# Deferred settling of the early expert blocks on the vector engine, with a new order of V blocks and an earlier first expert-input product in the hand-over from routing to expert outputs

A Trainium2 kernel in raw Bass, reviewed for correctness before it was run.

## The reference

~~~python
import math
import jax, jax.numpy as jnp
from jax import lax
import numpy as np
D_MODEL = 1024
BATCH = 1
SEQ = 256
DEPTH = 1
GRID_W = 64
WIN_H = 8
WIN_W = 16
NA_HEADS = 8
NA_HEAD_DIM = 64
NA_WIDTH = NA_HEADS * NA_HEAD_DIM
SG_GROUPS = 4
SG_GROUP_DIM = 128
SG_WIDTH = SG_GROUPS * SG_GROUP_DIM
SG_CHUNK = 128
IN_COLS = 3 * NA_WIDTH + 2 * SG_WIDTH + 2 * D_MODEL
PEER_HEADS = 8
PEER_N_KEYS = 128
PEER_N_EXPERTS = PEER_N_KEYS * PEER_N_KEYS
PEER_KEY_DIM = 256
PEER_HALF = PEER_KEY_DIM // 2
PEER_TOPK = 16
PEER_BLOCK = 128
DN_ALPHA = (2 * DEPTH) ** 0.25
DN_BETA = (8 * DEPTH) ** -0.25
LN_EPS = 1e-5
kernel_name = "hybrid_natten_sgu_peer_deepnorm"
def layer_norm(x, g, b):
    xf = x.astype(jnp.float32)
    mu = jnp.mean(xf, axis=-1, keepdims=True)
    xc = xf - mu
    var = jnp.mean(xc * xc, axis=-1, keepdims=True)
    y = xc * lax.rsqrt(var + LN_EPS)
    return (y * g.astype(jnp.float32) + b.astype(jnp.float32)).astype(x.dtype)
def neighbourhood_attention(q, k, v, rpb):
    b, s, h, dh = q.shape
    rows = s // GRID_W
    kh = min(WIN_H, rows)
    kw = WIN_W
    qg = q.reshape(b, rows, GRID_W, h, dh)
    kg = k.reshape(b, rows, GRID_W, h, dh)
    vg = v.reshape(b, rows, GRID_W, h, dh)
    cols = np.arange(GRID_W)
    col_start = np.clip(cols - kw // 2, 0, GRID_W - kw)
    col_idx = col_start[:, None] + np.arange(kw)[None, :]
    dc = col_idx - cols[:, None] + (WIN_W - 1)
    scale = dh ** -0.5
    def row_block(r):
        rs = jnp.clip(r - kh // 2, 0, rows - kh)
        q_r = lax.dynamic_index_in_dim(qg, r, axis=1, keepdims=False)
        k_r = lax.dynamic_slice_in_dim(kg, rs, kh, axis=1)[:, :, col_idx]
        v_r = lax.dynamic_slice_in_dim(vg, rs, kh, axis=1)[:, :, col_idx]
        dr = rs + jnp.arange(kh) - r + (WIN_H - 1)
        bias = rpb[:, dr[None, :, None], dc[:, None, :]]
        logits = jnp.einsum('bqhd,bkqwhd->bhqkw', q_r, k_r).astype(jnp.float32) * scale
        logits = logits + bias.astype(jnp.float32)[None]
        p = jax.nn.softmax(logits.reshape(b, h, GRID_W, kh * kw), axis=-1)
        p = p.reshape(b, h, GRID_W, kh, kw).astype(v.dtype)
        return jnp.einsum('bhqkw,bkqwhd->bqhd', p, v_r)
    out = lax.map(row_block, jnp.arange(rows))
    return out.transpose(1, 0, 2, 3, 4).reshape(b, s, h * dh)
def spatial_gating(u, v, norm_g, norm_b, w_s, b_s):
    b, s, _ = u.shape
    n = s // SG_CHUNK
    v = layer_norm(v, norm_g, norm_b)
    vc = v.reshape(b, n, SG_CHUNK, SG_GROUPS, SG_GROUP_DIM)
    mixed = jnp.einsum('gpq,bnqgc->bnpgc', w_s, vc) + b_s.T[None, None, :, :, None]
    return u * mixed.reshape(b, s, SG_WIDTH)
def peer_layer(x, wq, subkeys1, subkeys2, u_tab, v_tab):
    b, s, d = x.shape
    xb = x.reshape(b * s // PEER_BLOCK, PEER_BLOCK, d)
    def block(xt):
        q = (xt @ wq).reshape(PEER_BLOCK, PEER_HEADS, PEER_KEY_DIM)
        s1 = jnp.einsum('thd,nd->thn', q[..., :PEER_HALF], subkeys1).astype(jnp.float32)
        s2 = jnp.einsum('thd,nd->thn', q[..., PEER_HALF:], subkeys2).astype(jnp.float32)
        v1, i1 = lax.top_k(s1, PEER_TOPK)
        v2, i2 = lax.top_k(s2, PEER_TOPK)
        cand = (v1[..., :, None] + v2[..., None, :]).reshape(PEER_BLOCK, PEER_HEADS, PEER_TOPK * PEER_TOPK)
        vals, pos = lax.top_k(cand, PEER_TOPK)
        e1 = jnp.take_along_axis(i1, pos // PEER_TOPK, axis=-1)
        e2 = jnp.take_along_axis(i2, pos % PEER_TOPK, axis=-1)
        ids = e1 * PEER_N_KEYS + e2
        g = jax.nn.softmax(vals, axis=-1)
        a = jnp.einsum('td,thkd->thk', xt, u_tab[ids])
        hid = (jax.nn.gelu(a.astype(jnp.float32)) * g).astype(xt.dtype)
        return jnp.einsum('thk,thkd->td', hid, v_tab[ids])
    return lax.map(block, xb).reshape(b, s, d)
def setup_inputs(seed: int = 0) -> dict:
    key = jax.random.key(seed)
    ks = jax.random.split(key, 20)
    f32 = jnp.float32
    nrm = lambda k, shp, sc: jax.random.normal(k, shp, f32) * sc
    L = DEPTH
    return {
        "x": nrm(ks[0], (BATCH, SEQ, D_MODEL), 1.0),
        "w_in": nrm(ks[1], (L, D_MODEL, IN_COLS), D_MODEL ** -0.5),
        "na_rpb": nrm(ks[2], (L, NA_HEADS, 2 * WIN_H - 1, 2 * WIN_W - 1), 0.1),
        "sg_norm_g": 1.0 + nrm(ks[3], (L, SG_WIDTH), 0.02),
        "sg_norm_b": nrm(ks[4], (L, SG_WIDTH), 0.02),
        "sg_spatial_w": nrm(ks[5], (L, SG_GROUPS, SG_CHUNK, SG_CHUNK), SG_CHUNK ** -0.5),
        "sg_spatial_b": 1.0 + nrm(ks[6], (L, SG_GROUPS, SG_CHUNK), 0.02),
        "w_branch_na": nrm(ks[7], (L, NA_WIDTH, D_MODEL), NA_WIDTH ** -0.5),
        "w_branch_sg": nrm(ks[8], (L, SG_WIDTH, D_MODEL), SG_WIDTH ** -0.5),
        "w_out": nrm(ks[9], (L, D_MODEL, D_MODEL), DN_BETA * D_MODEL ** -0.5),
        "ln1_g": 1.0 + nrm(ks[10], (L, D_MODEL), 0.02),
        "ln1_b": nrm(ks[11], (L, D_MODEL), 0.02),
        "peer_wq": nrm(ks[12], (L, D_MODEL, PEER_HEADS * PEER_KEY_DIM), D_MODEL ** -0.5),
        "peer_subkeys1": nrm(ks[13], (L, PEER_N_KEYS, PEER_HALF), PEER_HALF ** -0.5),
        "peer_subkeys2": nrm(ks[14], (L, PEER_N_KEYS, PEER_HALF), PEER_HALF ** -0.5),
        "peer_u": nrm(ks[15], (L, PEER_N_EXPERTS, D_MODEL), D_MODEL ** -0.5),
        "peer_v": nrm(ks[16], (L, PEER_N_EXPERTS, D_MODEL), DN_BETA),
        "ln2_g": 1.0 + nrm(ks[17], (L, D_MODEL), 0.02),
        "ln2_b": nrm(ks[18], (L, D_MODEL), 0.02),
    }
def reference(x, w_in, na_rpb, sg_norm_g, sg_norm_b, sg_spatial_w, sg_spatial_b,
              w_branch_na, w_branch_sg, w_out, ln1_g, ln1_b, peer_wq, peer_subkeys1,
              peer_subkeys2, peer_u, peer_v, ln2_g, ln2_b):
    b, s, _ = x.shape
    splits = np.cumsum([NA_WIDTH, NA_WIDTH, NA_WIDTH, SG_WIDTH, SG_WIDTH, D_MODEL]).tolist()
    for l in range(DEPTH):
        proj = x @ w_in[l]
        q, k, v, su, sv, ga, gb = jnp.split(proj, splits, axis=-1)
        hd = (b, s, NA_HEADS, NA_HEAD_DIM)
        y_na = neighbourhood_attention(q.reshape(hd), k.reshape(hd), v.reshape(hd), na_rpb[l])
        y_sg = spatial_gating(jax.nn.gelu(su), jax.nn.gelu(sv), sg_norm_g[l], sg_norm_b[l],
                              sg_spatial_w[l], sg_spatial_b[l])
        merged = jax.nn.sigmoid(ga) * (y_na @ w_branch_na[l]) + jax.nn.sigmoid(gb) * (y_sg @ w_branch_sg[l])
        x = layer_norm(DN_ALPHA * x + merged @ w_out[l], ln1_g[l], ln1_b[l])
        y_peer = peer_layer(x, peer_wq[l], peer_subkeys1[l], peer_subkeys2[l], peer_u[l], peer_v[l])
        x = layer_norm(DN_ALPHA * x + y_peer, ln2_g[l], ln2_b[l])
    return x
_drawn_inputs = setup_inputs
def setup_inputs(seed=0):
    import zlib
    import numpy as np
    out = dict(_drawn_inputs(seed))
    spreads = {}
    factors = {'na_rpb': 2.869,
     'sg_norm_g': 3.716,
     'sg_norm_b': 3.712,
     'sg_spatial_b': 3.512,
     'ln2_g': 2.87,
     'ln2_b': 2.903}
    for name, (base, spread) in spreads.items():
        noise = np.random.default_rng([zlib.crc32(name.encode()), seed]).standard_normal(out[name].shape)
        drawn = base * np.exp(spread * noise) if base else spread * noise
        out[name] = __import__('jax').numpy.asarray(drawn.astype(out[name].dtype))
    for name, factor in factors.items():
        out[name] = (out[name] * factor).astype(out[name].dtype)
    return out
~~~

## The kernel before

This version passed the check below.

Parts that the change does not touch are left out, as marked.

~~~python
import math
import concourse.bass as bass
from concourse import mybir
F32 = mybir.dt.float32
F32R = mybir.dt.float32r
U32 = mybir.dt.uint32
ALU = mybir.AluOpType
ACT = mybir.ActivationFunctionType
AX_X = mybir.AxisListType.X
P = 128
D = 1024
T = 256
TB = T // P
KD = D // P
HEADS, DH = 8, 64
GRID_W, ROWS = 64, T // 64
WIN_H, WIN_W = 8, 16
RPB_W = 2 * WIN_W - 1
RPB_H = 2 * WIN_H - 1
W5 = 512
KW = W5 // P
GROUPS = 4
PH = 8
NK = 128
TOPK = 16
SLOTS = PH * TOPK
NEXP = NK * NK
ALPHA = 2.0 ** 0.25
EPS = 1e-5
LOWEST = -3.0e38
MASKED = -1.0e30
NB = NK
NPRE = 42
NDUR = 32
NEARLY = NPRE + NDUR
PARTS = 4
PT = T // PARTS
PB = NDUR // PARTS
CHUNKS = ["q", "k", "v", "ga0", "ga1", "gb0", "gb1", "sv", "su", "na", "sg", "o0", "o1", "w0", "w1", "w2", "w3"]
COL0 = {"q": 0, "k": W5, "v": 2 * W5, "su": 3 * W5, "sv": 4 * W5,
        "ga0": 5 * W5, "ga1": 6 * W5, "gb0": 7 * W5, "gb1": 8 * W5}
NHC = 2 * len(CHUNKS)
JOBS = []
# ... lines 44 to 48 left out
JOB = {n: j for j, (n, _) in enumerate(JOBS)}
JOB_OF_HC = {h: j for j, (_, hs) in enumerate(JOBS) for h in hs}
LAST_HC = {j: hs[-1] for j, (_, hs) in enumerate(JOBS)}
HC = {n: 2 * c for c, n in enumerate(CHUNKS)}
ATT0 = HC["ga0"]
PICKS_AT = {HC["w2"]: [0, 1], HC["w2"] + 1: [2, 3], HC["w3"]: [4, 5, 6], HC["w3"] + 1: [7, 8, 9]}
PICKED = 10
STEPS = 6 * PH - PICKED + 3 * 2 * TB
Q = 32
NQ = P // Q
def free(ap, *dims, start=0):
    return bass.AP(ap.tensor, ap.offset + start, [list(ap.ap[0]), *[list(d) for d in dims]])
def hybrid_block(nc, x, w_in, na_rpb, sg_norm_g, sg_norm_b, sg_spatial_w, sg_spatial_b, w_branch_na,
# ... lines 62 to 115 left out
    G = sb("G", [P, NK * T], 25 * K1)
# ... lines 117 to 147 left out
    ps = nc.psum_tensor("ps", [P, 8, 512], F32).__enter__()
    def acc(j):
        return ps[:, 2 * (j % 2):2 * (j % 2) + 2, :].rearrange("p a b -> p (a b)")
    names = ["x_in", "rpb_in", "ws_in", "bs_in", "sgn_in", "ln1_in", "sk_in", "ln2_in",
# ... lines 152 to 156 left out
             "act_hi_done", "act_lo_done", "key_scores", "sc_copied", "soft_in", "soft_exp", "route_done",
             "routeT_done", "routeT_copied", "onehots", "g_bank", "g_copied", "g_scaled", "settled_mult", "settled_copy",
             "u_in0", "u_in1", "v_in0", "v_in1", "u_read", "u_turned", "uT_hi_done", "uT_lo_done", "v_hi_done",
             "v_lo_done", "a_done", "act_done", "hid_done", "hid_m", "hid_h", "y_done", "z_done", "out_ready",
             "stored", "dve"]
    s = {n: nc.semaphore(n).__enter__() for n in names}
    class Chain:
# ... lines 164 to 169 left out
        def wait(self, n=None):
            self.eng.wait_ge(self.sem, self.n if n is None else n)
    u_dram = peer_u[0]
    v_dram = peer_v[0]
    def chunk_source(n):
        if n in COL0:
            return w_in[0, :, COL0[n]:COL0[n] + W5].rearrange("(p k) n -> p k n", p=P)
        if n in ("na", "sg"):
            w = w_branch_na if n == "na" else w_branch_sg
            return w[0].rearrange("(k p) n -> p k n", p=P)
        c = int(n[1]) * W5
        if n[0] == "w":
            return peer_wq[0, :, c:c + W5].rearrange("(p k) n -> p k n", p=P)
        return w_out[0, :, c:c + W5].rearrange("(k p) n -> p k n", p=P)
    def half_source(hc):
# ... lines 185 to 188 left out
        return raw.rearrange("p (k n) -> p k n", k=KD)[:, (hc % 2) * KW:(hc % 2 + 1) * KW, :]
    blocks = nc.Block()
    block = blocks.__enter__()
    @block.sync
    def _(sp):
        sp.dma_start(xres[:], x[0].rearrange("(b p) d -> p b d", p=P)).then_inc(s["x_in"], 16)
        for c, n in enumerate(CHUNKS):
            if c >= 2:
                sp.wait_ge(s["w_lo_done"], 2 * (c - 1))
            dst = w_raw[:, c % 2, :].rearrange("p (k n) -> p k n", k=KW if n in ("na", "sg") else KD)
            sp.dma_start(dst, chunk_source(n)).then_inc(s[f"w_in{c % 2}"], 16)
            if c == 0:
# ... lines 201 to 203 left out
            if c == 1:
                for h in range(HEADS):
                    for r in range(ROWS):
                        at = (h * RPB_H + WIN_H - ROWS + r) * RPB_W + WIN_W - GRID_W
                        src = bass.AP(na_rpb.tensor, na_rpb.offset + at,
                                      [[1, GRID_W], [RPB_W, ROWS], [1, GRID_W]])
                        b, p0 = r // 2, GRID_W * (r % 2)
                        dst = bias[p0:p0 + GRID_W, h, b, :].rearrange("p (r c) -> p r c", r=ROWS)
                        sp.dma_start(dst, src).then_inc(s["rpb_in"], 16)
                sp.dma_start(bsT, sg_spatial_b[0].rearrange("g p -> p g"),
                             allow_slow_non_contiguous=True).then_inc(s["bs_in"], 16)
                sp.dma_start(sgn_g[:], sg_norm_g[0:1, :].broadcast_to([P, W5])).then_inc(s["sgn_in"], 16)
                sp.dma_start(sgn_b[:], sg_norm_b[0:1, :].broadcast_to([P, W5])).then_inc(s["sgn_in"], 16)
                sp.dma_start(ln1g[:], ln1_g[0:1, :].broadcast_to([P, D])).then_inc(s["ln1_in"], 16)
                sp.dma_start(ln1b[:], ln1_b[0:1, :].broadcast_to([P, D])).then_inc(s["ln1_in"], 16)
        def load_u(b, slot):
            sp.dma_start(u_raw[:, slot, :], u_dram[bass.ds(b * P, P), :]).then_inc(s[f"u_in{slot}"], 16)
        def load_u_squares(b, slot):
            rows = u_dram[bass.ds(b * P, P), :].rearrange("(c i) (a m) -> a i c m", c=NQ, a=NQ)
            for a in range(NQ):
                sp.dma_start(u_raw[a * Q:(a + 1) * Q, slot, :].rearrange("p (c m) -> p c m", c=NQ), rows[a]) \
                    .then_inc(s[f"u_in{slot}"], 16)
        def load_v(b, slot):
            sp.dma_start(v_raw[:, slot, :], v_dram[bass.ds(b * P, P), :]).then_inc(s[f"v_in{slot}"], 16)
        sp.wait_ge(s["mrg_lo_done"], 2)
        for slot in range(2):
            load_u(NB - NPRE + slot, slot)
        with sp.Fori(1, NPRE // 2) as i:
            for slot in range(2):
                sp.wait_ge(s["u_read"], 2 * i + slot - 1)
                load_u(2 * i + (NB - NPRE + slot), slot)
        sp.wait_ge(s["a_done"], NPRE)
        for slot in range(2):
            load_v(NB - NEARLY + slot, slot)
        for part in range(PARTS):
            with sp.Fori(0, PB // 2) as i:
                for slot in range(2):
                    sp.wait_ge(s["u_read"], 2 * i + (NPRE + PB * part + slot - 1))
                    load_u(2 * i + (NB - NPRE - PB * (part + 1) + slot), slot)
        sp.wait_ge(s["u_read"], NEARLY - 1)
        load_u(0, 0)
        sp.wait_ge(s["u_read"], NEARLY)
        load_u_squares(1, 1)
        with sp.Fori(1, NEARLY // 2) as i:
            for slot in range(2):
                sp.wait_ge(s["v_lo_done"], 4 * i + (2 * slot - 2))
                load_v(2 * i + (NB - NEARLY + slot), slot)
        for slot in range(2):
            if slot == 0:
                sp.wait_ge(s["u_read"], NEARLY + 1)
            else:
                sp.wait_ge(s["u_turned"], 1)
            load_u_squares(2 + slot, slot)
            sp.wait_ge(s["v_lo_done"], 2 * (NEARLY + slot - 1))
            load_v(slot, slot)
        with sp.Fori(1, (NB - NEARLY) // 2 - 1) as i:
            for slot in range(2):
                sp.wait_ge(s["u_turned"], 2 * i + slot)
                load_u_squares(2 * i + (2 + slot), slot)
                sp.wait_ge(s["v_lo_done"], 4 * i + 2 * (NEARLY + slot - 1))
                load_v(2 * i + slot, slot)
        for slot in range(2):
            sp.wait_ge(s["v_lo_done"], 2 * (NB + slot - 3))
            load_v(NB - NEARLY - 2 + slot, slot)
        sp.wait_ge(s["hid_h"], NB)
        sp.dma_start(ln2g[:], ln2_g[0:1, :].broadcast_to([P, D])).then_inc(s["ln2_in"], 16)
        sp.dma_start(ln2b[:], ln2_b[0:1, :].broadcast_to([P, D])).then_inc(s["ln2_in"], 16)
        for b in range(TB):
            sp.wait_ge(s["out_ready"], b + 1)
            sp.dma_start(out[0, b * P:(b + 1) * P, :], xres[:, b, :]).then_inc(s["stored"], 16)
        sp.wait_ge(s["stored"], 16 * TB)
    @block.gpsimd
    def _(pool):
# ... lines 277 to 281 left out
        pool.iota(iota[:], [[1, P]], base=0, channel_multiplier=0,
                  allow_small_or_imprecise_dtypes=True).then_inc(s["ident_ready"], 1)
        pool.wait_ge(s["ident_ready"], 2)
        pool.memset(eps, EPS).then_inc(s["ident_ready"], 1)
# ... lines 286 to 306 left out
    def _(act):
# ... lines 308 to 320 left out
        def evacuate(j):
# ... lines 322 to 331 left out
            elif name in ("sv", "su"):
                dst = sv_sb if name == "sv" else su_sb
                free_acc(act.activation(dst[:].rearrange("p a b -> p (a b)"), a, ACT.Gelu_apprx_tanh), j)
            elif name in ("w0", "w1", "w2", "w3"):
                i = int(name[1])
                if i >= 2:
                    act.wait_ge(s["key_scores"], i - 1)
# ... lines 339 to 367 left out
        for hc in range(NHC + 2):
# ... lines 369 to 374 left out
            for j in range(len(JOBS)):
                if LAST_HC[j] == hc - 1 and not JOBS[j][0].startswith(("na", "sg", "o")):
                    evacuate(j)
            h = hc - ATT0 - 1
            if 0 <= h < HEADS:
                attention_exp(h)
            if 0 <= h - 2 < HEADS:
                copy_probT(h - 2)
            if h - 4 >= 1 and (h - 4) % 2 == 1 and h - 4 < HEADS:
                yna_split((h - 4) // 2)
            if hc == HC["sv"] + 2:
# ... lines 386 to 394 left out
            if hc == HC["w0"]:
                sqrt_var(1, TB)
                split_act(1, 6)
            if HC["w0"] + 3 <= hc and (hc - HC["w0"] - 3) % 2 == 0 and (hc - HC["w0"] - 3) // 2 < 4:
                copy_scores((hc - HC["w0"] - 3) // 2)
        def round_uT(n, banks, dst):
# ... lines 401 to 403 left out
        def pre_slot(k):
            return uT3_hi[:] if k % 3 == 2 else uT_hi[:, k % 3]
        def pre_six(i, last):
            for k in range(6):
                if not (last and k >= 4):
                    round_uT(6 * i + k + 2, 6 - 4 * (k % 2), pre_slot(k + 2))
                act.wait_ge(s["a_done"], 6 * i + k + 1)
                act.activation(G[:, bass.ds((6 * i + (NB - NPRE + k)) * T, T)], ps[:, k % 2, 0:T],
                               ACT.Gelu_apprx_tanh).then_inc(s["act_done"], 1)
        round_uT(0, 6, pre_slot(0))
        round_uT(1, 2, pre_slot(1))
        with act.Fori(0, NPRE // 6 - 1) as i:
            pre_six(i, False)
        pre_six(NPRE // 6 - 1, True)
        act.wait_ge(s["soft_in"], 1)
        act.activation(gw[:].rearrange("p a b -> p (a b)"), gw[:].rearrange("p a b -> p (a b)"), ACT.Exp) \
            .then_inc(s["soft_exp"], 1)
        act.wait_ge(s["routeT_done"], 1)
        for n, dst in enumerate((e1T, e2T, gT)):
            act.activation(dst[:], ps[:, 4 + n, 0:T], ACT.Copy).then_inc(s["routeT_copied"], 1)
        G3 = G[:].rearrange("p (e t) -> p e t", t=T)
        def during(part, i, slot):
            h = PB * part + 2 * i + slot
            n = NPRE + h
            todo = NB - NPRE - PB * part
            round_uT(n + 1, 6, uT_hi[:, 1 - slot])
            act.wait_ge(s["a_done"], n + 1)
            act.activation(early[:].rearrange("p a b -> p (a b)")[:, bass.ds((2 * i + slot) * T, T)],
                           ps[:, 4 + slot, 0:T], ACT.Gelu_apprx_tanh).then_inc(s["act_done"], 1)
            for q in range(2):
                act.wait_ge(s["g_bank"], 2 * h + q + 1)
                act.activation(G3[:, 0:todo, bass.ds(8 * h + 4 * q, 4)],
                               ps[:, 2 * slot + q, :].rearrange("p (t e) -> p e t", t=4)[:, 0:todo, :], ACT.Copy) \
                    .then_inc(s["g_copied"], 1)
        round_uT(NPRE, 6, uT_hi[:, 0])
        for part in range(PARTS):
            if part:
                act.wait_ge(s["settled_mult"], part)
            with act.Fori(0, PB // 2) as i:
                for slot in range(2):
                    during(part, i, slot)
            top = NB - NPRE - PB * part
            if part < PARTS - 1:
                act.wait_ge(s["act_done"], NPRE + PB * (part + 1))
                act.activation(G3[:, top - PB:top, PT * (part + 1):T], early[:, :, PT * (part + 1):T], ACT.Copy) \
                    .then_inc(s["settled_copy"], 1)
                act.wait_ge(s["settled_copy"], part + 1)
        def round_v(slot, landed):
            act.wait_ge(s[f"v_in{slot}"], landed)
            for d in range(2):
                act.activation(v_hi[:, slot, d * 512:(d + 1) * 512], v_raw[:, slot, d * 512:(d + 1) * 512],
                               ACT.Copy).then_inc(s["v_hi_done"], 1)
        def round_turned(n, slot):
            act.wait_ge(s["u_turned"], n - NEARLY)
            act.activation(uT_hi[:, slot].rearrange("p a b -> p (a b)"),
                           uT_raw[:, slot].rearrange("p a b -> p (a b)"), ACT.Copy).then_inc(s["uT_hi_done"], 1)
        act.wait_ge(s["settled_mult"], PARTS)
        round_turned(NEARLY + 1, 1)
        for slot in range(2):
            round_v(slot, 16)
        with act.Fori(1, NEARLY // 2) as i:
            for slot in range(2):
                act.wait_ge(s["y_done"], 2 * i + slot - 1)
                round_v(slot, 16 * i + 16)
        act.wait_ge(s["y_done"], NEARLY - 1)
        round_v(0, 16 * (NEARLY // 2) + 16)
        def pair(i, head, tail):
            for slot in range(2):
                n = 2 * i + slot
                act.wait_ge(s["a_done"], n + 1)
                if not head:
                    act.wait_ge(s["hid_done"], n - 1)
                act.activation(act_e[:, slot, :], ps[:, 4 + slot, 0:T], ACT.Gelu_apprx_tanh) \
                    .then_inc(s["act_done"], 1)
                if not tail:
                    round_turned(n + 2, slot)
                if tail and slot == 1:
                    continue
                act.wait_ge(s["y_done"], n)
                round_v(1 - slot, 16 * i + 16 if slot == 0 else 16 * i + 32)
        pair(NEARLY // 2, True, False)
        with act.Fori(NEARLY // 2 + 1, NB // 2 - 1) as i:
            pair(i, False, False)
        pair(NB // 2 - 1, False, True)
        sqrt_var(2, TB)
    @block.vector
    def _(dve):
        ch = Chain(dve, s["dve"])
        def split_act(first_tp, first_hi):
            for g in range(4):
# ... lines 494 to 496 left out
                dve.tensor_tensor(dst, ps[:, 4 + g, :], hi, ALU.subtract).then_inc(s["act_lo_done"], 1)
        def layer_norm(n, src, width, g, b, dst, done, gb_in, blocks=TB):
            parts = width // 512
            ch.wait()
            for t in range(blocks):
                for q in range(parts):
                    ch.step(dve.bn_stats(stats[:, 12 * t + 6 * q:12 * t + 6 * q + 6],
                                         src[:, t, 512 * q:512 * q + 512]))
            for t in range(blocks):
                ch.wait()
                dve.bn_aggr(mv[:, 2 * t:2 * t + 2], stats[:, 12 * t:12 * t + 6 * parts]) \
# ... lines 508 to 511 left out
            dve.wait_ge(gb_in, 32)
            for t in range(blocks):
                ch.step(dve.tensor_scalar(dst[:, t, :], src[:, t, :], mv[:, 2 * t:2 * t + 1],
                                          rstd[:, t:t + 1], ALU.subtract, ALU.mult))
                ch.wait()
                ch.step(dve.tensor_tensor(dst[:, t, :], dst[:, t, :], g[:], ALU.mult))
                ch.wait()
                dve.tensor_tensor(dst[:, t, :], dst[:, t, :], b[:], ALU.add).then_inc(done, 1)
        split_act(0, 0)
        def logits(h):
# ... lines 522 to 525 left out
            dve.scalar_tensor_tensor(prob[:, h % 2], ps[:, 4, :].rearrange("p (b k) -> p b k", b=TB), DH ** -0.5,
                                     free(bias[:, h, 0, :], (T, TB), (-1, T), start=T - 1),
                                     ALU.mult, ALU.add).then_inc(s["logit_done"], 1)
            dve.wait_ge(s["logit_done"], h + 1)
            m = rmax[:, 2 * (h % 2):2 * (h % 2) + 2]
            ch.step(dve.tensor_reduce(m, prob[:, h % 2], AX_X, ALU.max))
            ch.wait()
            dve.tensor_scalar(m, m, -1.0, None, ALU.mult).then_inc(s["max_done"], 1)
        def normalise(h):
            dve.wait_ge(s["exp_done"], 2 * h + 2)
# ... lines 536 to 538 left out
            for b in range(TB):
                dve.tensor_scalar(prob[:, h % 2, b, :], prob[:, h % 2, b, :], r[:, b:b + 1], None,
                                  ALU.mult).then_inc(s["prob_ready"], 1)
        def yna_split(pair):
            dve.wait_ge(s["yna_hi_done"], pair + 1)
            dve.tensor_tensor(yna_lo[:, pair, :], ps[:, 6, 0:T], yna_hi[:, pair, :].bitcast(F32),
                              ALU.subtract).then_inc(s["yna_lo_done"], 1)
        def gate_spatial():
            dve.wait_ge(s["bs_in"], 16)
            dve.wait_ge(s["acc_free%d" % (JOB["su"] % 2)], JOB["su"] // 2 + 1)
            for b in range(TB):
                dve.wait_ge(s["mix_done"], b + 1)
                for g in range(GROUPS):
                    dve.scalar_tensor_tensor(ysg[:, b, g * P:(g + 1) * P], ps[:, 6 + b, g * P:(g + 1) * P],
                                             bsT[:, g:g + 1], su_sb[:, b, g * P:(g + 1) * P],
                                             ALU.add, ALU.mult).then_inc(s["ysg_done"], 1)
        def ysg_split():
            for b in range(2):
# ... lines 557 to 560 left out
        def merge(j):
# ... lines 562 to 571 left out
            else:
# ... lines 573 to 578 left out
                dve.scalar_tensor_tensor(mrg_lo[:, 4 * i:4 * i + 4, :].rearrange("p a b -> p (a b)"),
                                         ga, 0.5, hi, ALU.mult, ALU.subtract).then_inc(s["mrg_lo_done"], 1)
        def residual(i):
            j = JOB["o0"] + i
            dve.wait_ge(s["w_used"], LAST_HC[j] + 1)
            cols = xres[:, :, i * W5:(i + 1) * W5]
            dve.scalar_tensor_tensor(cols, cols, ALPHA, acc(j).rearrange("p (b n) -> p b n", b=TB),
                                     ALU.mult, ALU.add).then_inc(s[f"acc_free{j % 2}"], 1)
        def top16(vals, idx, src, spare):
            ch.step(dve.max(vals[:, 0:8], src))
# ... lines 589 to 610 left out
        def rest_uT(n, banks, hi, lo):
            dve.wait_ge(s["uT_hi_done"], n + 1)
            dve.tensor_tensor(lo.rearrange("p a b -> p (a b)"), ps[:, banks:banks + 2, :].rearrange("p a b -> p (a b)"),
                              hi.rearrange("p a b -> p (a b)").bitcast(F32), ALU.subtract) \
                .then_inc(s["uT_lo_done"], 1)
        def pre_split(step):
            for n in range(step * NPRE // STEPS, (step + 1) * NPRE // STEPS):
                rest_uT(n, 6 - 4 * (n % 2), *pre_slots(n))
        for hc in range(NHC + 2):
# ... lines 620 to 632 left out
            if 0 <= h - 1 < HEADS:
                normalise(h - 1)
            if h - 4 >= 1 and (h - 4) % 2 == 1 and h - 4 < HEADS:
                yna_split((h - 4) // 2)
            if hc == HC["sv"] + 2:
# ... lines 638 to 671 left out
        for t in range(TB):
            for f, dst in enumerate((e1f, e2f)):
# ... lines 674 to 679 left out
                ch.wait()
                ch.step(dve.tensor_tensor(e, e, keys, ALU.mult))
                pre_split(step + 1)
                ch.wait()
# ... lines 684 to 686 left out
        dve.wait_ge(s["soft_exp"], 1)
        ch.step(dve.tensor_reduce(gsum, gwr, AX_X, ALU.add))
        ch.wait()
        ch.step(dve.reciprocal(ginv, gsum))
        ch.wait()
        dve.tensor_tensor(gwr, gwr, free(ginv, (1, TB * PH), (0, TOPK)), ALU.mult) \
            .then_inc(s["route_done"], 1)
        dve.wait_ge(s["routeT_copied"], 3)
        G3 = G[:].rearrange("p (e t) -> p e t", t=T)
        def scale_four(group, bank, part):
            dve.wait_ge(s["g_copied"], group + 1)
            first = NB - NPRE - PB * part
            cells = G3[:, first:NB, bass.ds(4 * group, 4)]
            dve.tensor_tensor(cells, ps[:, bank, :].rearrange("p (t e) -> p e t", t=4)[:, first:NB, :], cells,
                              ALU.mult).then_inc(s["g_scaled"], 1)
        def onehots_four(group, q, first):
            if not first:
                dve.wait_ge(s["g_bank"], group - 1)
            dve.tensor_tensor(onehot2[:, 4 * q:4 * q + 4, :], free(iota[:, 0:1], (0, 4), (1, NK)),
                              e2T[:, bass.ds(4 * group, 4)].unsqueeze(2).broadcast_to([P, 4, NK]), ALU.is_equal)
            for k in range(4):
                ins = dve.tensor_scalar(onehot1g[:, 4 * q + k, :], iota[:], e1T[:, bass.ds(4 * group + k, 1)],
                                        gT[:, bass.ds(4 * group + k, 1)], ALU.is_equal, ALU.mult)
            ins.then_inc(s["onehots"], 1)
        def during(part, i, slot, head):
            h = PB * part + 2 * i + slot
            for q in range(2):
                onehots_four(2 * h + q, q, head)
            rest_uT(NPRE + h + 1, 6, uT_hi[:, 1 - slot], uT_lo[:, 1 - slot])
            for q in range(2):
                if not (head or (isinstance(i, int) and i == 0 and slot == 0)):
                    scale_four(2 * h + q - 2, 2 * (1 - slot) + q, part)
        rest_uT(NPRE, 6, uT_hi[:, 0], uT_lo[:, 0])
        for part in range(PARTS):
            for slot in range(2):
                during(part, 0, slot, part == 0 and slot == 0)
            with dve.Fori(1, PB // 2) as i:
                for slot in range(2):
                    during(part, i, slot, False)
            for q in range(2):
                scale_four(2 * (PB * (part + 1) - 1) + q, 2 + q, part)
            top = NB - NPRE - PB * part
            dve.wait_ge(s["act_done"], NPRE + PB * (part + 1))
            cells = G3[:, top - PB:top, 0:PT * (part + 1)]
            dve.tensor_tensor(cells, cells, early[:, :, 0:PT * (part + 1)], ALU.mult) \
                .then_inc(s["settled_mult"], 1)
            dve.wait_ge(s["settled_mult"], part + 1)
            if part < PARTS - 1:
                dve.wait_ge(s["settled_copy"], part + 1)
        def rest_v(n, slot):
            for d in range(2):
                dve.wait_ge(s["v_hi_done"], 2 * n + d + 1)
                dve.tensor_tensor(v_lo[:, slot, d * 512:(d + 1) * 512], v_raw[:, slot, d * 512:(d + 1) * 512],
                                  v_hi[:, slot, d * 512:(d + 1) * 512].bitcast(F32),
                                  ALU.subtract).then_inc(s["v_lo_done"], 1)
        def split_hidden(n, slot, hidden, head):
            if not head:
                dve.wait_ge(s["y_done"], n - 1)
            dve.tensor_copy(hid_hi[:, slot, :], hidden).then_inc(s["hid_h"], 1)
            dve.wait_ge(s["hid_h"], n + 1)
            dve.tensor_tensor(hid_lo[:, slot, :], hidden, hid_hi[:, slot, :].bitcast(F32),
                              ALU.subtract).then_inc(s["hid_done"], 1)
        def turn(landed, slot):
            dve.wait_ge(s[f"u_in{slot}"], landed)
            dve.transpose(uT_raw[:, slot].rearrange("p k (c i) -> p c k i", c=NQ),
                          u_raw[:, slot, :].rearrange("p (c j k) -> p c k j", c=NQ, k=KD)).then_inc(s["u_turned"], 1)
        def rest_turned(n, slot):
            dve.wait_ge(s["uT_hi_done"], n + 1)
            dve.tensor_tensor(uT_lo[:, slot].rearrange("p a b -> p (a b)"),
                              uT_raw[:, slot].rearrange("p a b -> p (a b)"),
                              uT_hi[:, slot].rearrange("p a b -> p (a b)").bitcast(F32), ALU.subtract) \
                .then_inc(s["uT_lo_done"], 1)
        turn(16 * (NEARLY // 2 + NQ), 1)
        for slot in range(2):
            split_hidden(slot, slot, G[:, (NB - NEARLY + slot) * T:(NB - NEARLY + slot + 1) * T], True)
            rest_v(slot, slot)
        rest_turned(NEARLY + 1, 1)
        with dve.Fori(1, NEARLY // 2) as i:
            for slot in range(2):
                split_hidden(2 * i + slot, slot, G[:, bass.ds((2 * i + (NB - NEARLY + slot)) * T, T)], False)
                rest_v(2 * i + slot, slot)
        def pair(j, tail):
            for slot in range(2):
                n = 2 * j + (NEARLY + slot)
                dve.wait_ge(s["act_done"], n + 1)
                dve.tensor_tensor(act_e[:, slot, :], act_e[:, slot, :], G[:, bass.ds((2 * j + slot) * T, T)], ALU.mult) \
                    .then_inc(s["hid_m"], 1)
                dve.wait_ge(s["hid_m"], n - NEARLY + 1)
                split_hidden(n, slot, act_e[:, slot, :], False)
                if not tail:
                    before = NEARLY // 2 + (1 if slot == 0 else 0)
                    turn(16 * NQ * j + (16 * before + 16 * NQ * (1 + slot)), slot)
                rest_v(n, slot)
                if not tail:
                    rest_turned(n + 2, slot)
        with dve.Fori(0, (NB - NEARLY) // 2 - 1) as j:
            pair(j, False)
        pair((NB - NEARLY) // 2 - 1, True)
        dve.wait_ge(s["y_done"], NB)
        for t in range(TB):
            ch.step(dve.scalar_tensor_tensor(xres[:, t, :], xres[:, t, :], ALPHA,
                                             ps[:, 2 * t:2 * t + 2, :].rearrange("p a b -> p (a b)"),
                                             ALU.mult, ALU.add))
        layer_norm(2, xres, D, ln2g, ln2b, xres, s["out_ready"], s["ln2_in"])
    @block.tensor
    def _(pe):
# ... lines 793 to 816 left out
        def scores(h):
            pe.wait_ge(s["acc_free1"], 1)
            if h == 0:
                pe.wait_ge(s["tp_copied"], 2)
            else:
                pe.wait_ge(s["logit_done"], h)
            p0 = DH * (h % 2)
            for b in range(TB):
                ins = pe.matmul(ps[:, 4, b * T:(b + 1) * T], qT[p0:p0 + DH, h // 2, b * P:(b + 1) * P],
                                kT[p0:p0 + DH, h // 2, :], start=True, stop=True)
            ins.then_inc(s["score_done"], 1)
        def transpose_probs(h):
# ... lines 829 to 836 left out
        def times_v(h):
            pe.wait_ge(s["probT_copied"], h + 1)
            pe.wait_ge(s["acc_free0"], 2)
            if h >= 2 and h % 2 == 0:
                pe.wait_ge(s["yna_lo_done"], h // 2)
            p0 = DH * (h % 2)
# ... lines 843 to 846 left out
        def mix():
            pe.wait_ge(s["yna_lo_done"], HEADS // 2)
            for b in range(TB):
                pe.wait_ge(s["sgln_done"], b + 1)
                for g in range(GROUPS):
                    ins = pe.matmul(ps[:, 6 + b, g * P:(g + 1) * P], wsT[:, g, :], sv_sb[:, b, g * P:(g + 1) * P],
                                    start=True, stop=True)
                ins.then_inc(s["mix_done"], 1)
        def transpose_ysg():
# ... lines 856 to 879 left out
        for hc in range(NHC + 2):
# ... lines 881 to 935 left out
            if hc == HC["o1"] + 1:
# ... lines 937 to 941 left out
                transpose_rows((s["x1_ready"], TB), free_bank)
            if hc >= HC["w0"] + 2 and (hc - HC["w0"] - 2) % 2 == 0 and (hc - HC["w0"] - 2) // 2 < 4:
                key_scores((hc - HC["w0"] - 2) // 2)
        def transpose_u(landed, slot, banks):
# ... lines 946 to 949 left out
            ins.then_inc(s["u_read"], 1)
        def expert_inputs(hi, lo, bank):
            for k in range(KD):
                for part in range(3):
                    ins = pe.matmul(ps[:, bank, 0:T], (hi, hi, lo)[part][:, k, :],
                                    (act_hi, act_lo, act_hi)[part][:, k, :],
                                    start=(k == 0 and part == 0), stop=(k == KD - 1 and part == 2))
            ins.then_inc(s["a_done"], 1)
        def pre_slots(k):
            return (uT3_hi[:], uT3_lo[:]) if k % 3 == 2 else (uT_hi[:, k % 3], uT_lo[:, k % 3])
        def pre_six(i, head, last):
            for k in range(6):
                n = 6 * i + k
                pe.wait_ge(s["uT_lo_done"], n + 1)
                if not (last and k >= 4):
                    transpose_u(48 * i + 16 * ((k + 2) // 2 + 1), k % 2, 6 - 4 * (k % 2))
                if not (head and k < 2):
                    pe.wait_ge(s["act_done"], n - 1)
                expert_inputs(*pre_slots(k), k % 2)
        pe.wait_ge(s["sc_copied"], 4)
        transpose_u(16, 0, 6)
        transpose_u(16, 1, 2)
        pre_six(0, True, False)
        with pe.Fori(1, NPRE // 6 - 1) as i:
            pre_six(i, False, False)
        pre_six(NPRE // 6 - 1, False, True)
        pe.wait_ge(s["act_done"], NPRE)
        pe.wait_ge(s["route_done"], 1)
        for n, src in enumerate((e1f, e2f, gw)):
            for t in range(TB):
                ins = pe.transpose(ps[:, 4 + n, t * P:(t + 1) * P], src[:, t, :], ident[:])
        ins.then_inc(s["routeT_done"], 1)
        def during(part, i, slot, head):
            h = PB * part + 2 * i + slot
            n = NPRE + h
            pe.wait_ge(s["uT_lo_done"], n + 1)
            transpose_u(8 * (NPRE + PB * part) + 16 * i + 16 + 16 * slot, 1 - slot, 6)
            pe.wait_ge(s["act_done"], n - 1)
            expert_inputs(uT_hi[:, slot], uT_lo[:, slot], 4 + slot)
            for q in range(2):
                pe.wait_ge(s["onehots"], 2 * h + q + 1)
                if not head:
                    pe.wait_ge(s["g_copied"], 2 * h + q - 3)
                    pe.wait_ge(s["g_scaled"], 2 * h + q - 3)
                for k in range(4):
                    ins = pe.matmul(ps[:, 2 * slot + q, k * NK:(k + 1) * NK], onehot2[:, 4 * q + k, :],
                                    onehot1g[:, 4 * q + k, :], start=True, stop=True)
                ins.then_inc(s["g_bank"], 1)
        pe.wait_ge(s["routeT_copied"], 3)
        transpose_u(8 * NPRE + 16, 0, 6)
        for part in range(PARTS):
            if part == 0:
                for slot in range(2):
                    during(0, 0, slot, True)
            with pe.Fori(1 if part == 0 else 0, PB // 2) as i:
                for slot in range(2):
                    during(part, i, slot, False)
        def expert_outputs(slot, opens, closes):
            for t in range(TB):
                for part in range(3):
                    h = (hid_hi, hid_lo, hid_hi)[part][:, slot, t * P:(t + 1) * P]
                    v = (v_hi, v_hi, v_lo)[part]
                    for d in range(2):
                        ins = pe.matmul(ps[:, 2 * t + d, :], h, v[:, slot, d * 512:(d + 1) * 512],
                                        start=(opens and part == 0), stop=(closes and part == 2),
                                        skip_group_check=True)
            ins.then_inc(s["y_done"], 1)
        pe.wait_ge(s["g_copied"], T // 4)
        pe.wait_ge(s["g_scaled"], T // 4)
        def outputs_of(n, slot, opens, closes):
            pe.wait_ge(s["hid_done"], n + 1)
            pe.wait_ge(s["v_lo_done"], 2 * n + 2)
            expert_outputs(slot, opens, closes)
        outputs_of(0, 0, True, False)
        outputs_of(1, 1, False, False)
        with pe.Fori(1, NEARLY // 2) as i:
            for slot in range(2):
                outputs_of(2 * i + slot, slot, False, False)
        def pair(i, head):
            for slot in range(2):
                n = 2 * i + slot
                pe.wait_ge(s["uT_lo_done"], n + 1)
                if not head:
                    pe.wait_ge(s["act_done"], n - 1)
                expert_inputs(uT_hi[:, slot], uT_lo[:, slot], 4 + slot)
                if not (head and slot == 0):
                    outputs_of(n - 1, 1 - slot, False, False)
        pair(NEARLY // 2, True)
        with pe.Fori(NEARLY // 2 + 1, NB // 2) as i:
            pair(i, False)
        outputs_of(NB - 1, 1, False, True)
    blocks.__exit__(None, None, None)
_INS = ["x", "w_in", "na_rpb", "sg_norm_g", "sg_norm_b", "sg_spatial_w", "sg_spatial_b", "w_branch_na",
        "w_branch_sg", "w_out", "ln1_g", "ln1_b", "peer_wq", "peer_subkeys1", "peer_subkeys2", "peer_u",
        "peer_v", "ln2_g", "ln2_b"]
_OUTS = [((1, T, D), "float32")]
def kernel(**inputs):
    import numpy as _np
    import concourse.bacc as _bacc
    from concourse import mybir as _mybir
    from concourse.bass_utils import run_bass_kernel_spmd as _run
    nc = _bacc.Bacc("TRN2", target_bir_lowering=False, num_devices=1)
    arrays, args = {}, []
    for name in _INS:
        a = inputs[name]
        if name == "na_rpb":
            a = _np.asarray(a)[:, :, ::-1, ::-1]
        a = _np.ascontiguousarray(a)
        arrays[f"in_{name}_dram"] = a
        args.append(nc.dram_tensor(f"in_{name}_dram", a.shape, _mybir.dt.from_np(a.dtype), kind="ExternalInput").ap())
    for i, (shape, dtype) in enumerate(_OUTS):
        dt = _mybir.dt.from_np(_np.dtype(dtype))
        args.append(nc.dram_tensor(f"out_{i}_dram", shape, dt, kind="ExternalOutput").ap())
# ... lines 1063 to 1067 left out
~~~

## The change

The change removes stalls at the ends of the four routing parts and at the hand-over to the output phase. Each part's settle multiply moves into the first step of the next part, after that step's one-hots are issued, so PE is fed while VectorE settles. The output phase now begins with the 42 pre blocks, which need no settling. The last settle is split in two halves so that ScalarE can round each V slot as soon as its half is free, and PE computes the inputs of index n = 74 (table block 0) before it waits for the routing weights.

~~~diff
--- before.py
+++ after.py
@@ -233,9 +233,9 @@
                 sp.wait_ge(s["u_read"], 2 * i + slot - 1)
                 load_u(2 * i + (NB - NPRE + slot), slot)
         sp.wait_ge(s["a_done"], NPRE)
         for slot in range(2):
-            load_v(NB - NEARLY + slot, slot)
+            load_v(NB - NPRE + slot, slot)
         for part in range(PARTS):
             with sp.Fori(0, PB // 2) as i:
                 for slot in range(2):
                     sp.wait_ge(s["u_read"], 2 * i + (NPRE + PB * part + slot - 1))
@@ -243,11 +243,15 @@
         sp.wait_ge(s["u_read"], NEARLY - 1)
         load_u(0, 0)
         sp.wait_ge(s["u_read"], NEARLY)
         load_u_squares(1, 1)
-        with sp.Fori(1, NEARLY // 2) as i:
+        with sp.Fori(1, NPRE // 2) as i:
             for slot in range(2):
                 sp.wait_ge(s["v_lo_done"], 4 * i + (2 * slot - 2))
+                load_v(2 * i + (NB - NPRE + slot), slot)
+        with sp.Fori(0, NDUR // 2) as i:
+            for slot in range(2):
+                sp.wait_ge(s["v_lo_done"], 4 * i + (2 * NPRE + 2 * slot - 2))
                 load_v(2 * i + (NB - NEARLY + slot), slot)
         for slot in range(2):
             if slot == 0:
                 sp.wait_ge(s["u_read"], NEARLY + 1)
@@ -456,12 +460,12 @@
         def round_turned(n, slot):
             act.wait_ge(s["u_turned"], n - NEARLY)
             act.activation(uT_hi[:, slot].rearrange("p a b -> p (a b)"),
                            uT_raw[:, slot].rearrange("p a b -> p (a b)"), ACT.Copy).then_inc(s["uT_hi_done"], 1)
-        act.wait_ge(s["settled_mult"], PARTS)
+        for slot in range(2):
+            act.wait_ge(s["settled_mult"], PARTS + slot)
+            round_v(slot, 16)
         round_turned(NEARLY + 1, 1)
-        for slot in range(2):
-            round_v(slot, 16)
         with act.Fori(1, NEARLY // 2) as i:
             for slot in range(2):
                 act.wait_ge(s["y_done"], 2 * i + slot - 1)
                 round_v(slot, 16 * i + 16)
@@ -707,33 +711,38 @@
             for k in range(4):
                 ins = dve.tensor_scalar(onehot1g[:, 4 * q + k, :], iota[:], e1T[:, bass.ds(4 * group + k, 1)],
                                         gT[:, bass.ds(4 * group + k, 1)], ALU.is_equal, ALU.mult)
             ins.then_inc(s["onehots"], 1)
+        def settle(part, b0, blocks):
+            first = NB - NPRE - PB * (part + 1) + b0
+            cells = G3[:, first:first + blocks, 0:PT * (part + 1)]
+            dve.tensor_tensor(cells, cells, early[:, b0:b0 + blocks, 0:PT * (part + 1)], ALU.mult) \
+                .then_inc(s["settled_mult"], 1)
         def during(part, i, slot, head):
             h = PB * part + 2 * i + slot
+            begins = isinstance(i, int) and slot == 0
             for q in range(2):
                 onehots_four(2 * h + q, q, head)
+            if begins and part:
+                dve.wait_ge(s["act_done"], NPRE + PB * part)
+                dve.wait_ge(s["g_copied"], 2 * PB * part)
+                settle(part - 1, 0, PB)
             rest_uT(NPRE + h + 1, 6, uT_hi[:, 1 - slot], uT_lo[:, 1 - slot])
             for q in range(2):
-                if not (head or (isinstance(i, int) and i == 0 and slot == 0)):
-                    scale_four(2 * h + q - 2, 2 * (1 - slot) + q, part)
+                if not head:
+                    scale_four(2 * h + q - 2, 2 * (1 - slot) + q, part - 1 if begins else part)
+            if begins and part:
+                dve.wait_ge(s["settled_mult"], part)
+                dve.wait_ge(s["settled_copy"], part)
         rest_uT(NPRE, 6, uT_hi[:, 0], uT_lo[:, 0])
         for part in range(PARTS):
             for slot in range(2):
                 during(part, 0, slot, part == 0 and slot == 0)
             with dve.Fori(1, PB // 2) as i:
                 for slot in range(2):
                     during(part, i, slot, False)
-            for q in range(2):
-                scale_four(2 * (PB * (part + 1) - 1) + q, 2 + q, part)
-            top = NB - NPRE - PB * part
-            dve.wait_ge(s["act_done"], NPRE + PB * (part + 1))
-            cells = G3[:, top - PB:top, 0:PT * (part + 1)]
-            dve.tensor_tensor(cells, cells, early[:, :, 0:PT * (part + 1)], ALU.mult) \
-                .then_inc(s["settled_mult"], 1)
-            dve.wait_ge(s["settled_mult"], part + 1)
-            if part < PARTS - 1:
-                dve.wait_ge(s["settled_copy"], part + 1)
+        for q in range(2):
+            scale_four(T // 4 - 2 + q, 2 + q, PARTS - 1)
         def rest_v(n, slot):
             for d in range(2):
                 dve.wait_ge(s["v_hi_done"], 2 * n + d + 1)
                 dve.tensor_tensor(v_lo[:, slot, d * 512:(d + 1) * 512], v_raw[:, slot, d * 512:(d + 1) * 512],
@@ -755,17 +764,25 @@
             dve.tensor_tensor(uT_lo[:, slot].rearrange("p a b -> p (a b)"),
                               uT_raw[:, slot].rearrange("p a b -> p (a b)"),
                               uT_hi[:, slot].rearrange("p a b -> p (a b)").bitcast(F32), ALU.subtract) \
                 .then_inc(s["uT_lo_done"], 1)
+        for slot in range(2):
+            split_hidden(slot, slot, G[:, (NB - NPRE + slot) * T:(NB - NPRE + slot + 1) * T], True)
+        dve.wait_ge(s["act_done"], NEARLY)
+        for half in range(2):
+            settle(PARTS - 1, half * (PB // 2), PB // 2)
+        for slot in range(2):
+            rest_v(slot, slot)
         turn(16 * (NEARLY // 2 + NQ), 1)
-        for slot in range(2):
-            split_hidden(slot, slot, G[:, (NB - NEARLY + slot) * T:(NB - NEARLY + slot + 1) * T], True)
-            rest_v(slot, slot)
+        with dve.Fori(1, NPRE // 2) as i:
+            for slot in range(2):
+                split_hidden(2 * i + slot, slot, G[:, bass.ds((2 * i + (NB - NPRE + slot)) * T, T)], False)
+                rest_v(2 * i + slot, slot)
         rest_turned(NEARLY + 1, 1)
-        with dve.Fori(1, NEARLY // 2) as i:
-            for slot in range(2):
-                split_hidden(2 * i + slot, slot, G[:, bass.ds((2 * i + (NB - NEARLY + slot)) * T, T)], False)
-                rest_v(2 * i + slot, slot)
+        with dve.Fori(0, NDUR // 2) as i:
+            for slot in range(2):
+                split_hidden(2 * i + (NPRE + slot), slot, G[:, bass.ds((2 * i + (NB - NEARLY + slot)) * T, T)], False)
+                rest_v(2 * i + (NPRE + slot), slot)
         def pair(j, tail):
             for slot in range(2):
                 n = 2 * j + (NEARLY + slot)
                 dve.wait_ge(s["act_done"], n + 1)
@@ -1013,8 +1030,11 @@
                         ins = pe.matmul(ps[:, 2 * t + d, :], h, v[:, slot, d * 512:(d + 1) * 512],
                                         start=(opens and part == 0), stop=(closes and part == 2),
                                         skip_group_check=True)
             ins.then_inc(s["y_done"], 1)
+        pe.wait_ge(s["uT_lo_done"], NEARLY + 1)
+        pe.wait_ge(s["act_done"], NEARLY - 1)
+        expert_inputs(uT_hi[:, 0], uT_lo[:, 0], 4)
         pe.wait_ge(s["g_copied"], T // 4)
         pe.wait_ge(s["g_scaled"], T // 4)
         def outputs_of(n, slot, opens, closes):
             pe.wait_ge(s["hid_done"], n + 1)
@@ -1027,12 +1047,12 @@
                 outputs_of(2 * i + slot, slot, False, False)
         def pair(i, head):
             for slot in range(2):
                 n = 2 * i + slot
-                pe.wait_ge(s["uT_lo_done"], n + 1)
-                if not head:
+                if not (head and slot == 0):
+                    pe.wait_ge(s["uT_lo_done"], n + 1)
                     pe.wait_ge(s["act_done"], n - 1)
-                expert_inputs(uT_hi[:, slot], uT_lo[:, slot], 4 + slot)
+                    expert_inputs(uT_hi[:, slot], uT_lo[:, slot], 4 + slot)
                 if not (head and slot == 0):
                     outputs_of(n - 1, 1 - slot, False, False)
         pair(NEARLY // 2, True)
         with pe.Fori(NEARLY // 2 + 1, NB // 2) as i:
~~~

## The check

The check is the build for the chip, then a run in the instruction-level simulator with its race detector on. The run must end, and the outputs must be finite and agree with the reference within bounds. The ways it can end:

A. it passes
B. a data race: two accesses to the same memory (SBUF, PSUM or DRAM) that nothing orders, a PSUM bank conflict among them
C. a semaphore race: a wait that different increments can meet, or an increment or clear that is not ordered with a wait and can change what the wait sees
D. deadlock or hang: instructions wait on each other for ever, whether the build finds the cycle, the simulator stops, or the run times out
E. NaN or inf turns up in an output or on the way
F. wrong values: finite, but they differ from the reference by more than the check allows
G. a read of memory that was never written or still holds another tile's data, or an access out of bounds
H. the build refuses the kernel: no space, an operand or instruction that the hardware rules do not allow, or a check of the builder such as low-precision accumulation
I. the chip stops the program with an error

## The review, before the run

**Part boundaries.** In `during(part, 0, 0)` VectorE issues the one-hots, waits `act_done >= NPRE + PB*part` and `g_copied >= 2*PB*part`, then settles.
- Part 1 needs tokens 0..63, which are 16 groups, and `2*8*1 = 16`.
- The settled blocks start at `NB-NPRE-PB*part`. The delayed `scale_four` uses `part - 1`, so it starts 8 blocks higher and is disjoint.
- ScalarE's copy of `early` covers tokens from `PT*part` up, while the settle covers those below, so they are disjoint.
- ScalarE overwrites `early` only after `settled_mult >= part` and its own `settled_copy` wait.
- Scaling of the newly settled blocks starts in slot 1, after `settled_copy >= part`.

**Deadlock at the boundary.** ScalarE blocks on `settled_mult >= part`. VectorE reaches the settle needing `g_bank` up to 2h, which PE produced in step h-1, and the `act_done` and `g_copied` counts above, which ScalarE gave before it blocks. `rest_uT(NPRE+h+1)`, which needs ScalarE again, comes after the settle. PE at h=8p needs `g_scaled >= 16p-2`, given in step 8p-1. At 8p+1 it needs 16p, given in step 8p. No cycle.

**Last settle.** `settled_mult` is 3 after the parts, then 4 and 5. ScalarE waits `PARTS + slot`, which is 4 and 5, and then writes `v_hi`. That matches a `v_hi` that shares space with the halves of `early`; the allocation is not shown. Blocks 54..61 are read by `split_hidden` only after forty later splits with self-waits on `hid_h`. Safe.

**V order.** Loads run 86..127, 54..85, 0..53, and the hidden reads follow the same order. Reloading slot for index m needs `v_lo_done >= 2(m-1)`. The second loop has `4*i + 2*NPRE + 2*slot - 2` with m = 42+2i+slot, which agrees. 42+32 = 74, so later counts hold.

**PE.** `expert_inputs` for n=74 waits `uT_lo_done >= 75` and `act_done >= 73`, so bank 4 is free of the n=72 read. Outputs use banks 0..3, still behind `g_copied` and `g_scaled` at 64. `pair(37, True)` skips slot 0, so `a_done` counts match.

**u path.** `turn` waits 16*(37+4) = 656 on `u_in1`. `round_turned(75)` brings `uT_hi_done` to 76, which `rest_turned` waits for. ScalarE's `round_v` calls precede `round_turned`, and VectorE's `rest_v` calls precede `turn`, so the orders agree.

**Least trusted place: VectorE between the last `scale_four` and the first `split_hidden`.** `scale_four(T // 4 - 2 + q, 2 + q, PARTS - 1)` writes G blocks 62..127 at tokens 248..251 and 252..255. The next VectorE instruction is `dve.tensor_copy(hid_hi[:, slot, :], hidden)` with `hidden` = G block 86, all 256 tokens. It therefore reads tokens 248..255 of block 86, just written.

With `head=True` the `y_done` wait is skipped. `scale_four`'s `g_copied` wait stands before its own multiply. The `g_scaled` increment is awaited only by PE. Nothing on VectorE waits for the multiply to complete.

The old code had `dve.wait_ge(s["settled_mult"], part + 1)` after the scales and before any split, and that wait closed this hazard. The new code moves the last settle after the splits and gives it no VectorE wait.

The Trainium skill's VectorE page says a same-engine read after write is not made safe by the drain and was measured returning stale tails without a semaphore. The kernel follows that rule elsewhere. `hid_m` is waited on by VectorE right after its own in-place multiply, `hid_h` sits between copy and subtract, and ScalarE waits on its own `act_done` before copying `early`. A detector that requires those waits should report this pair. The second split is covered by the first one's `hid_h` wait.

**Numerics.** Only the accumulation order changes. If the detector ignored same-engine pairs, values would probably still be right.

Chances: A 15%, B 76%, C 2%, D 3%, E 0.5%, F 2%, G 1%, H 0.5%, I 0%.

Forecast: B

## The result

The version failed with a data race.

~~~text
RaceCondition: Single-core race (core 0)
READ(G_97) without proper synchronization with prior op WRITE(G_97) which is DVE instruction #873, but this READ is only synchronized with DVE instructions through #871.
Prior Instruction I-3349 : DVE TensorTensor out=[dt.float32@G_97_set:R[DVE_tmp_3358][[32768, 128], [256, 66], [1, 4]]] in=[dt.float32@ps_set+62:[[4096, 128], [1, 66], [128, 4]], dt.float32@G_97_set:R[DVE_tmp_3358][[32768, 128], [256, 66], [1, 4]]] op=AluOpType.mult  update:S[g_scaled]++1
Current Instruction I-3376 : DVE TensorCopy out=[dt.float32r@hid_hi_114_set:[[512, 128], [1, 256]]] in=[dt.float32@G_97_set+22016:[[32768, 128], [1, 256]]]  update:S[hid_h]++1
~~~

## The repair

A later version passed the same check. Against the failing version:

~~~diff
--- before.py
+++ after.py
@@ -759,31 +759,33 @@
             dve.wait_ge(s[f"u_in{slot}"], landed)
             dve.transpose(uT_raw[:, slot].rearrange("p k (c i) -> p c k i", c=NQ),
                           u_raw[:, slot, :].rearrange("p (c j k) -> p c k j", c=NQ, k=KD)).then_inc(s["u_turned"], 1)
         def rest_turned(n, slot):
             dve.wait_ge(s["uT_hi_done"], n + 1)
             dve.tensor_tensor(uT_lo[:, slot].rearrange("p a b -> p (a b)"),
                               uT_raw[:, slot].rearrange("p a b -> p (a b)"),
                               uT_hi[:, slot].rearrange("p a b -> p (a b)").bitcast(F32), ALU.subtract) \
                 .then_inc(s["uT_lo_done"], 1)
+        dve.wait_ge(s["g_scaled"], T // 4)
         for slot in range(2):
             split_hidden(slot, slot, G[:, (NB - NPRE + slot) * T:(NB - NPRE + slot + 1) * T], True)
         dve.wait_ge(s["act_done"], NEARLY)
         for half in range(2):
             settle(PARTS - 1, half * (PB // 2), PB // 2)
         for slot in range(2):
             rest_v(slot, slot)
         turn(16 * (NEARLY // 2 + NQ), 1)
         with dve.Fori(1, NPRE // 2) as i:
             for slot in range(2):
                 split_hidden(2 * i + slot, slot, G[:, bass.ds((2 * i + (NB - NPRE + slot)) * T, T)], False)
                 rest_v(2 * i + slot, slot)
         rest_turned(NEARLY + 1, 1)
+        dve.wait_ge(s["settled_mult"], PARTS + 1)
         with dve.Fori(0, NDUR // 2) as i:
             for slot in range(2):
                 split_hidden(2 * i + (NPRE + slot), slot, G[:, bass.ds((2 * i + (NB - NEARLY + slot)) * T, T)], False)
                 rest_v(2 * i + (NPRE + slot), slot)
         def pair(j, tail):
             for slot in range(2):
                 n = 2 * j + (NEARLY + slot)
                 dve.wait_ge(s["act_done"], n + 1)
                 dve.tensor_tensor(act_e[:, slot, :], act_e[:, slot, :], G[:, bass.ds((2 * j + slot) * T, T)], ALU.mult) \
~~~

## Which parts matter

Each of these was run through the same check:

- only the part of the repair at lines 768 to 768 (from `for slot in range(2):`) of the failing version: passed the check
- only the part of the repair at lines 781 to 781 (from `with dve.Fori(0, NDUR // 2) as i:`) of the failing version: failed with a data race, as before

## Why

**The fault.** VectorE reads G while nothing on VectorE has waited for its last scaling multiplies. The trailing loop calls `scale_four(T // 4 - 2 + q, 2 + q, PARTS - 1)`. The next VectorE work is `split_hidden(slot, slot, G[:, (NB - NPRE + slot) * T:...], True)`. With `head` true it skips its `y_done` wait and starts with `dve.tensor_copy(hid_hi[:, slot, :], hidden)`.

**The reader.** `G_97_set+22016` is 86 * 256, which is block NB - NPRE. So the TensorCopy is the first split.

**The writer.** The message shows 66 blocks of 4 tokens, read from `ps_set+62`. The start block 62 is `NB - NPRE - PB * 3`, so this is part 3, and the PSUM bank is 0. The trailing calls use banks 2 and 3. Bank 0 comes from `2 * (1 - slot) + q` with slot 1 and q 0, and the register in the address places it in the `dve.Fori(1, PB // 2)` body. Blocks 62 to 127 include block 86.

**Why the order reaches only #871.** In the last trip, i = 3 and slot = 1 give h = 24 + 6 + 1 = 31. VectorE then issues:
1. the one-hots of groups 62 and 63;
2. `rest_uT`;
3. the scales of groups 60 and 61;
4. after the loop, the scales of groups 62 and 63.

The last wait before the split is `g_copied` at 64, inside the scale of group 63. ScalarE gives that increment after `g_bank` at 64, which PE gives after `onehots` at 64. So the chain returns to VectorE knowing that group 63's one-hots are done, and nothing later.

If that last one-hot is #871, `rest_uT` is #872 and the scale of group 60 is #873, as the message says. Scales of earlier steps precede those one-hots and are covered. Groups 60 to 63, tokens 240 to 255, are not, and the tool names the first of them.

**What the change removed.** Before, each part ended with its scales, then the settle, then `dve.wait_ge(s["settled_mult"], part + 1)`. The settle came later on VectorE, so waiting for it also covered the scales. The new code puts the last settle behind the first two splits, and no wait replaced the old one.

**The repair.** `dve.wait_ge(s["g_scaled"], T // 4)` before the first split removes the fault. Steps h = 1 to 31 scale groups 0 to 61 and the trailing loop scales 62 and 63. That makes 64 increments, so a count of 64 means every scale has completed. This is a real ordering of write before read, not a way to quiet the checker. With this line alone the check passed.

`dve.wait_ge(s["settled_mult"], PARTS + 1)` has nothing to do with the failure. Alone, it left the data race. It can be met, since 3 + 2 increments make 5. The blocks it guards, 54 to 61, are next read, after the settle itself, only behind the forty splits of the loop over `NPRE // 2`, each of which waits on `hid_h` from a later VectorE instruction.

**Not settled.** The numbers #871 to #873 fit the count above only if the waits are not numbered themselves; the message does not say. Whether the values would have been correct despite the race is not run.

## On a chip

The chip gives no guarantee here: the Trainium skill's page "VectorE: DVE Perf Modes" says the drain does not make a same-engine read after write safe, with stale data measured on trn2. In the cases that page measured, one intervening VectorE operation removed the effect; if that carries over, only group 63's scale, next to the copy, is exposed. In that scale block 86 is elements 96 to 99 of 264, not the tail, and the copy reads those tokens last, so harm looks unlikely, but no chip run is shown.

## The review in hindsight

The review was right on the cause and on the letter. The deciding step was to ask what VectorE itself waits for between the scales and the first split: "Nothing on VectorE waits for the multiply to complete." It backed this by finding the old `settled_mult` wait that used to close the pair, and by noting that `g_scaled` was awaited only on PE.

One flaw is real. It took only the two trailing scales as uncovered, "tokens 248..255 of block 86". It stopped at "`scale_four`'s `g_copied` wait stands before its own multiply" and did not follow that wait back. `g_copied` at 64 leads through `g_bank` to `onehots` at 64, and those one-hots precede the scales of groups 60 and 61 as well. So four scales were open, and the tool named the one of group 60, in bank 0 inside the loop.

Its judgement that blocks 54 to 61 were "Safe" because of the `hid_h` waits was borne out: the first repair line alone passed, without the wait on `settled_mult`.

## What to carry to other kernels

When an operation that an engine waits on is moved later, list what that wait also covered: on a compute engine, the earlier compute instructions of the engine that ran the operation were ordered by it too (a wait on one DMA need not cover earlier DMAs in this way). For a read of what the same engine wrote, with no explicit drain of that engine between the two, follow the waits before the read back through the other engines to the engine's own instructions, because its work after the latest instruction so reached is not ordered. A semaphore that only another engine awaits, as `g_scaled` was here, does not by itself order the engine that increments it: it helps only as far as a later signal from the other engine comes back and is awaited.
